# A change to a kernel

A Trainium2 kernel in raw Bass. Each change is traced through the code before it is run; then its result is given, and at the end why.

## The inputs

From the reference program:

~~~python
D_MODEL = 1024
BATCH = 1
SEQ = 256
DEPTH = 2
N_A_LAYERS = DEPTH // 2
N_B_LAYERS = DEPTH - N_A_LAYERS
RET_HEADS = 4
RET_QK_DIM = D_MODEL // RET_HEADS
RET_V_DIM = 2 * RET_QK_DIM
RET_CHUNK = 128
RET_THETA = 10000.0
RET_IN_WIDTH = 2 * RET_HEADS * RET_QK_DIM + 2 * RET_HEADS * RET_V_DIM
DIFF_HEADS = 8
DIFF_HEAD_DIM = D_MODEL // (2 * DIFF_HEADS)
DIFF_V_DIM = 2 * DIFF_HEAD_DIM
ROPE_THETA = 500000.0
ROPE_DIM = DIFF_HEAD_DIM // 4
Q_BLOCK = 128
PEER_HEADS = 8
PEER_N_KEYS = 128
PEER_N_EXPERTS = PEER_N_KEYS * PEER_N_KEYS
PEER_KEY_DIM = 256
PEER_TOPK = 16
PEER_CHUNK = 128
DN_ALPHA = (2 * DEPTH) ** 0.25
DN_BETA = (8 * DEPTH) ** -0.25
LN_EPS = 1e-5
DEPTH_2 = 1
CHUNK = 64
D_A = D_MODEL // 2
N_A = 64
H_A = D_A // N_A
LORA_W = max(32, int(round(1.8 * D_A ** 0.5 / 32)) * 32)
LORA_A = max(32, int(round(1.8 * D_A ** 0.5 / 32)) * 32)
LORA_G = max(32, int(round(0.6 * D_A ** 0.8 / 32)) * 32)
LNX_EPS = 64e-5
D_B = D_MODEL // 2
HD_B = 64
def setup_inputs(seed=0):
    out = dict(first_inputs(seed))
    for name, value in second_inputs(seed + 1).items():
        if name != "x":
            out[name + "_2"] = value
    return out
def setup_inputs(seed=0):
    import zlib
    import numpy as np
    out = dict(_drawn_inputs(seed))
    spreads = {}
    factors = {'diff_subln_g': 6.605,
     'rwkv_w_up_2': 8.0,
     'rwkv_a0_2': 5.395,
     'rwkv_k_k_2': 4.751,
     'rwkv_k_a_2': 3.59,
     'rwkv_lnx_g_2': 4.011,
     'rwkv_lnx_b_2': 8.0,
     'fox_q_norm_2': 7.01,
     'fox_k_norm_2': 7.829,
     'ffn2_norm_2': 3.04}
    for name, (base, spread) in spreads.items():
        noise = np.random.default_rng([zlib.crc32(name.encode()), seed]).standard_normal(out[name].shape)
        drawn = base * np.exp(spread * noise) if base else spread * noise
        out[name] = __import__('jax').numpy.asarray(drawn.astype(out[name].dtype))
    for name, factor in factors.items():
        out[name] = (out[name] * factor).astype(out[name].dtype)
    return out
~~~

## The kernel

This version passes the check below. Parts that the changes do not touch are left out, as marked.

~~~python
import math
from contextlib import ExitStack
import numpy as np
import concourse.bass as bass
from concourse import mybir
F32 = mybir.dt.float32
U32 = mybir.dt.uint32
FR = mybir.dt.float32r
ALU = mybir.AluOpType
ACT = mybir.ActivationFunctionType
AX = mybir.AxisListType.X
T = 256
# ... lines 13 to 23 left out
GATE_TILE = 62
# ... lines 25 to 34 left out
for _name, _w in (("ident", 128), ("iota", 128), ("causal", 256), ("dcos", 16), ("dsin", 16), ("mhalf", 8),
# ... lines 36 to 42 left out
def weight_tiles():
    out = []
    def add(name, idx, by="V"):
        out.append((name, idx, by))
    def peer(l):
        for i in range(16):
            add("peer_q", l * 16 + i)
        for i in range(128):
            add("peer_u", l * 128 + i, "V" if i < 3 else "P")
        for i in range(128):
            add("peer_v", l * 128 + i, "P" if i < 2 else "V")
# ... lines 54 to 88 left out
TILE = {(name, idx): i for i, (name, idx, _) in enumerate(TILES)}
SPLIT = [i for i, (_, _, by) in enumerate(TILES) if by]
NTH = {i: m for m, i in enumerate(SPLIT)}
class Signal:
    def __init__(self, sem):
        self.sem, self.n, self.value = sem, 0, {}
    def done(self, ins, *name):
        ins.then_inc(self.sem, 1)
        self.n += 1
        if name:
            self.value[name] = self.n
# ... lines 100 to 105 left out
    scalar_tensor_tensor = tensor_copy = memset = tensor_reduce = reciprocal = bn_stats = bn_aggr = op
    max = max_index = match_replace = tensor_tensor_scan = dma_start = op
def b3(ap, shape, at):
    return ap.unsqueeze(at).broadcast_to(shape)
def as32(ap):
    return ap.bitcast(F32)
def program(nc, A, out):
    ctx = ExitStack()
    with ctx:
        def sb(name, n):
            return ctx.enter_context(nc.sbuf_tensor(name, [128, n], F32))
        def sem(name):
            return ctx.enter_context(nc.semaphore(name))
        def both(name, n):
            at = -(-nc.sbuf_base // 32) * 32
            t = sb(name, n)
            return t, nc.alloc_sbuf_tensor_at(name + "_r", [128, n], FR, offset=at)
        def sbr(name, n):
            return ctx.enter_context(nc.sbuf_tensor(name, [128, n], FR))
        W, WF = both("W", 32768)
        ring = [sb(f"ring{i}", UNIT) for i in range(NR)]
# ... lines 127 to 133 stand in the diff
        sm = sb("small", 128)[:, :]
        selT = sb("selT", 768)
        oht, ohr = both("oht", 2048)
        xT = xTr[:, :].rearrange("p (c t) -> p c t", c=8)
        x = xt[:, :].rearrange("p (a d) -> p a d", a=2)
        psum = [ctx.enter_context(nc.psum_tensor(f"ps{i}", [128, 512], F32))[:, :] for i in range(8)]
        def C(name, w=None):
            return con[:, CON[name]:CON[name] + (w or CONW[name])]
        ident = C("ident")
        iota = C("iota")
        def pc(name, i=0, rows=slice(0, 128)):
            return col[rows, COLS[name] + i:COLS[name] + i + 1]
        def prow(r, n):
            return A["prow"][r:r + 1, 0:n].broadcast_to([128, n])
        class Area:
            def __init__(self, at=0):
                self.top = at
            def __call__(self, n, at=None):
                if at is not None:
                    self.top = at
                o = self.top
                self.top += n
                assert self.top <= 32768, self.top
                return W[:, o:o + n]
            def parts(self, chunks, at=None):
                if at is not None:
                    self.top = at
                o = self.top
                self(chunks * 512)
                return WF[:, o:o + chunks * 512].rearrange("p (c t) -> p c t", c=chunks)
        mm = Signal(sem("s_matmul"))
        hid = Signal(sem("s_hi"))
        lo_v = Signal(sem("s_lo_vector"))
        lo_p = Signal(sem("s_lo_gpsimd"))
        act = Signal(sem("s_scalar"))
        dve = Signal(sem("s_vector"))
        pool = Signal(sem("s_gpsimd"))
# ... lines 171 to 176 stand in the diff
        def at(signal, *name):
            return signal.sem, 0 if counting[0] else signal.value[name]
        def low(i):
            return at(lo_p if TILES[i][2] == "P" else lo_v, i)
        def arrived(i):
            return s_arrive[i % NR], 16 * (i // NR + 1)
        def loaded(name):
            return load_sem.get(name) or (s_out, 0)
        bank_of, held, before, emptied = {}, [None] * 8, {}, {}
        def ps(*name):
            return psum[bank_of[name]]
        def empties(signal, *name):
            emptied[name] = (signal.sem, signal.n)
        a_ = Area()
        tabs = a_(RT)
        R_CS, R_SC = tabs[:, 0:512], tabs[:, 512:1024]
        R_masks = tabs[:, 1024:].rearrange("p (h n) -> p h n", h=4)
        R_qk = [a_(512) for _ in range(2)]
        R_m1, R_m2, R_sT = a_(512), a_(512), a_(384)
        R_v, R_sg, R_yn = [[a_(512) for _ in range(2)] for _ in range(3)]
        R_st, R_mv, R_rr = a_(12), a_(4), a_(2)
        R_xq = [a_(512) for _ in range(2)]
        R_ygT = a_.parts(16)
        Wv = W[:, :].rearrange("p (a t) -> p a t", t=256)
        a_ = Area(PEER_A0 * 256)
        P_qT = a_(4096).rearrange("p (c t) -> p c t", c=16)
        P_sc = [a_(2048) for _ in range(2)]
        P_scw, P_cand, P_cw, P_s16, P_i16f = a_(2048), a_(2048), a_(256), a_(256), a_(256)
        P_topv, P_ev = a_(128), a_(128)
        P_jf = [a_(128) for _ in range(2)]
        P_ssum, P_rinv = a_(8), a_(8)
        P_picks = [[a_(128) for _ in range(3)] for _ in range(2)]
# ... lines 209 to 215 stand in the diff
        D_nat = [a_(2048).rearrange("p (a d) -> p a d", a=2) for _ in range(3)]
        D_r = [a_(128).rearrange("p (h d) -> p h d", h=16) for _ in range(4)]
        D_qT = a_(2048).rearrange("p (c t) -> p c t", c=8)
        D_kT = a_(2048).rearrange("p (c t) -> p c t", c=8)
        D_o = a_(2048).rearrange("p (a d) -> p a d", a=2)
        D_hd = {}
        for tt in range(2):
            for h0 in (0, 4):
                D_hd[tt, h0] = (a_(512).rearrange("p (m k) -> p m k", m=2), a_(512).rearrange("p (m k) -> p m k", m=2),
                                a_(256), a_(256), a_(2), a_(4))
        D_rr = a_(16).rearrange("p (a h) -> p a h", a=2)
        D_oT = a_.parts(8)
        D_names = ("diff_q", "kv_k", "kv_v")
        a_ = Area()
        F_xs = a_(2048).rearrange("p (a d) -> p a d", a=2)
        F_hid = a_.parts(22)
        F_t1, F_t2, F_t3 = ([oht[:, o:o + 256], oht[:, o + 256:o + 512]] for o in (512, 1024, 1536))
        M_xs = F_xs
        a_ = Area()
        M_BD = [a_(2048).rearrange("p (u n) -> p u n", u=16) for _ in range(5)]
# ... lines 236 to 251 left out
        M_fz = [oht[0:8, 1536:1792], oht[0:8, 1792:2048], selT[0:8, 192:448], selT[0:8, 448:704]]
# ... lines 253 to 265 left out
        M_yP = ohr[:, :].rearrange("p (c t) -> p c t", c=4)
        M_mT = Area().parts(8)
        M_os = oht[:, 0:512].rearrange("p (m k) -> p m k", m=2)
        M_op = oht[:, 512:1024].rearrange("p (m k) -> p m k", m=2)
        M_oaT = oht[:, 1024:1536].rearrange("p (m k) -> p m k", m=2)
# ... lines 271 to 304 left out
        P_ONES = [(GATE_TILE + 8 * j, min(GATE_TILE + 8 * j + 8, PEER_A0 + 40)) for j in range(6)]
        def tensor_program(pe):
# ... lines 307 to 316 left out
            def parts(stage, src, nchunk, among=tuple(range(8)), first=0):
                for c in range(first, nchunk, 2):
                    b = bank(stage, "T", c, among=among)
                    for j in range(2):
                        for tt in range(2):
                            ins = pe.transpose(b[:, j * 256 + tt * 128:j * 256 + tt * 128 + 128], src(tt, c + j), ident)
# ... lines 323 to 417 left out
                        parts(("ret", 3), lambda tt, c: R_yn[tt][:, c * 128:c * 128 + 128], 4)
                mat_out("ret_out", [TILE["ret_out", i] for i in range(16)], lambda k: R_ygT[:, k, :],
                        lambda k: [at(dve, ("ret", k // 4), "Tl", 2)] if k % 4 == 0 else [], ahead=last_head)
            def peer(l):
                pe.wait_ge(*at(dve, "norm", l, 0))
                parts(("peer", l), lambda tt, c: tok3(x, tt, c), 8)
                for i in range(0, 16, 2):
                    mat_t([TILE["peer_q", l * 16 + i + j] for j in range(2)], ("peer", l), "peer_q", l, i, first=i == 0)
                B7 = tuple(range(7))
                mm.done(pe.matmul(bank("peer_iota", l, among=(7,))[:, 0:128], ident, iota, start=True, stop=True), "peer_iota", l)
                pe.wait_ge(*at(dve, "peer_q", l, 14))
                pe.wait_ge(s_keys, 32 * (l + 1))
                for tt in range(2):
                    for g in range(4):
                        b = bank("peer_s", l, tt, g, among=B7)
                        for j in range(4):
                            hp = g * 4 + j
                            o = (hp % 8) * 128
                            ins = pe.matmul(b[:, j * 128:j * 128 + 128], P_qT[:, hp, tt * 128:tt * 128 + 128],
                                            P_keys[:, hp // 8 * UNIT + o:hp // 8 * UNIT + o + 128], start=True, stop=True)
                        mm.done(ins, "peer_s", l, tt, g)
# ... lines 439 to 447 stand in the diff
                        if i == PICK_TILE[tt]:
                            b = bank("peer_pick", l, tt, among=B7)
                            pe.wait_ge(*at(dve, "picks", l, tt))
# ... lines 451 to 456 stand in the diff
                mat_out(("peer_v", l), [TILE["peer_v", l * 128 + i] for i in range(128)], lambda k: P_prep[:, k % 4, :],
                        lambda k: [at(dve, "prep", l, k)])
            def diff():
                pe.wait_ge(*at(dve, "norm", 0, 1))
                parts("diff", lambda tt, c: tok3(x, tt, c), 8)
                for z in range(3):
                    for nb in range(2):
                        for _ in mat_n([TILE[D_names[z], nb * 4 + j] for j in range(4)], "diff", "diff_p", z, nb,
                                       first=z + nb == 0):
                            pass
                pe.wait_ge(*at(dve, "diff_rope"))
                parts("diff_q", lambda tt, c: tok3(D_nat[0], tt, c), 8)
                parts("diff_k", lambda tt, c: tok3(D_nat[1], tt, c), 8)
                for z in ("diff_q", "diff_k"):
                    for c in (4, 6):
                        pe.wait_ge(*(at(dve, z, "Tn", c) if c == 4 else at(act, z, "Tn", c)))
                def heads(tt, h0):
                    s, p, a2, aT, mx, ss = D_hd[tt, h0]
                    own = (tt * 2 + h0 // 4,)
                    for _ in range(tt):
                        yield
                    kw = 128 * (tt + 1)
                    for h in range(h0, h0 + 4):
# ... lines 480 to 490 left out
                        for kb in range(tt + 1):
                            ins = pe.transpose(b[:, kb * 128:kb * 128 + 128], a2[:, kb * 128:kb * 128 + 128], ident)
# ... lines 493 to 513 left out
            def mixer():
# ... lines 515 to 523 left out
                def rwkv():
# ... lines 525 to 531 left out
                    for c in range(0, 4, 2):
                        for name, wt, rows, chunk in (("w_up", M_upt, slice(0, 32), 12), ("a_up", M_upt, slice(32, 64), 12),
                                                      ("g_up", M_gpt, slice(0, 96), 13)):
# ... lines 535 to 581 left out
                    for z, bdm in enumerate((M_bBD, M_kBD)):
                        for g in range(4):
                            b = bank("bdT", z, g, among=RW)
                            for j in range(4):
                                ins = pe.transpose(b[:, j * 128:j * 128 + 128], bdm[:, g * 4 + j, :], ident)
# ... lines 587 to 641 left out
                def fox():
# ... lines 643 to 652 left out
                    for k in range(16):
                        ins = pe.matmul(b[0:8, 0:256], M_wf[:, k // 2 * 8:k // 2 * 8 + 8],
                                        as32(xT[:, k // 2, k % 2 * 256:k % 2 * 256 + 256]), start=k == 0, stop=k == 15)
# ... lines 656 to 668 left out
                    for tt in range(2):
                        kw = 128 * (tt + 1)
                        ob = None
                        for hp in range(4):
                            b = bank("fox_s", tt, hp, among=FX)
                            for m_ in range(2):
                                h = hp * 2 + m_
                                ov = b[:, m_ * 256:m_ * 256 + kw]
                                q = slice(m_ * 64, m_ * 64 + 64)
                                row = ident[0:8, h:h + 1]
# ... lines 679 to 681 left out
                                pe.matmul(ov, row.broadcast_to([8, 128]), M_fz[1][:, 0:kw], start=False, stop=False)
                                ins = pe.matmul(ov, M_fz[0][:, tt * 128:tt * 128 + 128], row.broadcast_to([8, kw]), start=False, stop=True)
# ... lines 684 to 688 left out
                            for m_ in range(2):
                                for kb in range(tt + 1):
                                    ins = pe.transpose(b[:, m_ * 256 + kb * 128:m_ * 256 + kb * 128 + 128],
                                                       M_os[:, m_, kb * 128:kb * 128 + 128], ident)
# ... lines 693 to 733 left out
        def scalar_program(a):
            todo = [0]
            def step(*args, name=(), **kw):
                a.wait_ge(act.sem, act.n)
                act.done(a.activation(*args, **kw), *name)
            def split(i):
                while todo[0] < len(SPLIT) and SPLIT[todo[0]] <= i:
# ... lines 741 to 744 left out
                    hid.done(a.activation(hi[m % NH][:, :], ring[j % NR][:, :], ACT.Copy), j)
                    todo[0] += 1
            def parts(stage, nchunk, dst, gain=None):
                for c in range(0, nchunk, 2):
                    pv = j2(ps(stage, "T", c))
                    a.wait_ge(*at(mm, stage, "T", c))
                    if gain is None:
                        act.done(a.activation(dst[:, c:c + 2, 0:256], pv, ACT.Copy), stage, "Th", c)
                    else:
                        for j in range(2):
                            act.done(a.activation(dst[:, c + j, 0:256], pv[:, j, :], ACT.Identity, scale=pc(gain, c + j)),
                                     stage, "Th", c)
            def natural(stage, nchunk, dst):
                for c in range(2, nchunk, 4):
                    a.wait_ge(*at(mm, stage, "T", c))
                    act.done(a.activation(dst[:, c:c + 2, :], j2(ps(stage, "T", c)), ACT.Copy), stage, "Tn", c)
                    empties(act, stage, "T", c)
            def rms(stage, xs, after):
                for k in range(4):
                    tt, half = k // 2, slice(k % 2 * 512, k % 2 * 512 + 512)
                    a.wait_ge(*at(dve, *after, k))
                    act.done(a.activation(xs[:, tt, half], x[:, tt, half], ACT.Square, accum_out=rs_q[:, tt, k % 2:k % 2 + 1]),
                             "squares", stage)
            def retention():
                parts("x0", 8, xT)
                for h in range(4):
# ... lines 771 to 777 left out
                    for tt in range(2):
                        a.wait_ge(*at(mm, "ret_v", h))
                        act.done(a.activation(R_v[tt], ps("ret_v", h, tt), ACT.Copy), "ret_v", h, tt)
# ... lines 781 to 792 left out
                        parts(("ret", 3), 4, R_ygT[:, 12:16, :])
            def peer(l):
                parts(("peer", l), 8, xT)
                for i in range(16):
                    split(TILE["peer_q", l * 16 + i] + 2)
                for tt in range(2):
                    for g in range(4):
                        a.wait_ge(*at(mm, "peer_s", l, tt, g))
                        act.done(a.activation(P_sc[tt][:, g * 512:g * 512 + 512], ps("peer_s", l, tt, g), ACT.Copy), "peer_s", l, tt, g)
                        empties(act, "peer_s", l, tt, g)
                def gelu(i):
                    a.wait_ge(*at(mm, "peer_u", l, i))
                    b = ps("peer_u", l, i)
                    act.done(a.activation(W[:, i * 256:i * 256 + 512] if i < GATE_TILE else b, b, ACT.Gelu_apprx_tanh), "gelu", l, i)
                    if i < GATE_TILE:
                        empties(act, "peer_u", l, i)
                def prep(k):
                    if k == 0:
                        a.wait_ge(*at(dve, "gated", l, 63))
                    if k == 126:
                        a.wait_ge(*at(dve, "gelu", l, 126))
# ... lines 814 to 819 stand in the diff
                        a.wait_ge(*at(dve, "gate_in", l, exps[i]))
                        act.done(a.activation(P_ev, P_ev, ACT.Exp), "gate_exp", l, exps[i])
# ... lines 822 to 827 stand in the diff
                        n = (t1 - t0) * 2
                        act.done(a.activation(W[:, t0 * 256:t1 * 256].rearrange("p (n i) -> p n i", n=n), b3(iota, [128, n, 128], 1),
                                              ACT.Identity, bias=1.0, scale=0.0), "ones", l)
                prep(0)
                prep(1)
                gelu(126)
                for k in range(128):
                    if k < 126:
                        prep(k + 2)
                    split(TILE["peer_v", l * 128 + k] + 2)
            def softmax(name, s, p, kw, mx, ss):
                a.wait_ge(*at(dve, "max", *name))
                for m in range(2):
                    act.done(a.activation(p[:, m, 0:kw], s[:, m, 0:kw], ACT.Exp, bias=mx[:, m:m + 1], scale=0.125,
                                          accum_out=ss[:, m:m + 1]), "exp", *name)
            def diff():
                parts("diff", 8, xT)
                a.wait_ge(*at(dve, "lam_in"))
                act.done(a.activation(D_ls[:, 2:4], D_ls[:, 0:2], ACT.Exp), "lam")
                for z in range(3):
                    for nb in range(2):
                        for j in range(4):
                            split(TILE[D_names[z], nb * 4 + j] + 2)
                        for tt in range(2):
                            a.wait_ge(*at(mm, "diff_p", z, nb))
                            act.done(a.activation(D_nat[z][:, tt, nb * 512:nb * 512 + 512], ps("diff_p", z, nb, tt), ACT.Copy),
# ... lines 854 to 857 left out
                def heads(tt, h0):
# ... lines 859 to 862 left out
                    for h in range(h0, h0 + 4):
# ... lines 864 to 867 left out
                        act.done(a.activation(aT[:, 0:kw], ps("diff_t", tt, h)[:, 0:kw], ACT.Copy), "diff_aT", tt, h)
# ... lines 869 to 871 left out
                    act.done(a.activation(D_o[:, tt, h0 * 128:h0 * 128 + 512], ps("diff_o", tt, h0), ACT.Copy), "diff_o", tt, h0)
# ... lines 873 to 877 left out
            def ffn(n, after):
                rms(("ffn", n), F_xs, after)
                parts(("ffn", n), 8, xT, f"ffn{n}")
                def cut(i):
                    a.wait_ge(*at(dve, "gated_h", n, i))
                    act.done(a.activation(F_hid[:, i, 0:256], F_t2[i % 2], ACT.Copy), "hidden", n, i)
# ... lines 884 to 895 left out
            def mixer():
# ... lines 897 to 899 left out
                def rwkv():
                    for i in range(7):
# ... lines 902 to 909 left out
                        act.done(a.activation(M_U[i % 2][:, :, 1:257], j2(ps("shift", i)), ACT.Copy), "shift", i)
# ... lines 911 to 917 left out
                    for c in range(0, 4, 2):
# ... lines 919 to 925 left out
                        act.done(a.activation(c4(M_gT)[:, c:c + 2, :], j2(ps("g_up", c)), ACT.Copy), "g_up", c)
# ... lines 927 to 930 left out
                    act.done(a.activation(M_eN, M_Lc, ACT.Exp, scale=-1.0), "decays")
# ... lines 932 to 941 left out
                    for lev in range(5):
                        for gp in (0, 2):
                            for g in (gp, gp + 1):
                                a.wait_ge(*at(mm, "T1", lev, g))
                                act.done(a.activation(h2(M_T1, g), ps("T1", lev, g), ACT.Copy), "T1", lev, g)
# ... lines 947 to 950 left out
                    for g in range(2):
                        a.wait_ge(*at(mm, "Vs", g))
                        act.done(a.activation(M_Vs[:, g * 512:g * 512 + 512], ps("Vs", g), ACT.Copy), "Vs", g)
                        empties(act, "Vs", g)
                        yield
                    for z, bdm in enumerate((M_bBD, M_kBD)):
                        for g in range(4):
                            a.wait_ge(*at(mm, "bdT", z, g))
                            act.done(a.activation(bdm[:, g * 4:g * 4 + 4, :].rearrange("p u n -> p (u n)"), ps("bdT", z, g), ACT.Copy),
# ... lines 960 to 963 left out
                    for n in range(4):
                        yield
                        a.wait_ge(*at(mm, "R", n))
                        act.done(a.activation(M_R.rearrange("p c v -> p (c v)"), ps("R", n)[:, 0:256], ACT.Copy), "R", n)
# ... lines 968 to 970 left out
                        act.done(a.activation(M_SA.rearrange("p c v -> p (c v)"), ps("SA", n)[:, 0:256], ACT.Copy), "SA", n)
                        empties(act, "SA", n)
                        a.wait_ge(*at(mm, "Y", n))
                        act.done(a.activation(Yv[:, :, n, :], ps("Y", n)[:, 0:256].rearrange("p (c v) -> p c v", c=4), ACT.Copy), "Y", n)
# ... lines 975 to 978 left out
                def fox():
                    while "shift" not in res:
                        yield
                    for z in range(3):
# ... lines 983 to 985 left out
                        for tt in range(2):
                            a.wait_ge(*at(mm, "fox_p", z))
                            act.done(a.activation(M_fnat[z][:, tt, :], ps("fox_p", z, tt), ACT.Copy), "fox_p", z, tt)
# ... lines 989 to 994 left out
                    step(M_fz[1], M_fz[1], ACT.Exp, scale=-1.0)
# ... lines 996 to 1003 left out
                    for tt in range(2):
                        kw = 128 * (tt + 1)
                        for hp in range(4):
# ... lines 1007 to 1012 left out
                            act.done(a.activation(M_oaT[:, :, 0:kw], ps("fox_t", tt, hp).rearrange("p (m k) -> p m k", m=2)[:, :, 0:kw],
                                                  ACT.Copy), "fox_aT", tt, hp)
# ... lines 1015 to 1017 left out
                        act.done(a.activation(o[:, tt, :], ps("fox_o", tt), ACT.Copy), "fox_o", tt)
# ... lines 1019 to 1040 left out
                for g in range(2):
                    a.wait_ge(*at(dve, "y", g))
                    act.done(a.activation(M_yP[:, 2 * g:2 * g + 2, 0:256], c4(M_yT)[:, 2 * g:2 * g + 2, :], ACT.Copy), "yP", g)
# ... lines 1044 to 1056 left out
        def vector_program(v):
            todo = [0]
            def step(fn, *args, name=()):
                if dve.n:
                    v.wait_ge(dve.sem, dve.n)
                dve.done(fn(*args), *name)
            def tt_(out, a, b, op, name=()):
                step(v.tensor_tensor, out, a, b, op, name=name)
# ... lines 1065 to 1073 left out
            def split(i):
                while todo[0] < len(SPLIT) and SPLIT[todo[0]] <= i:
                    m, j = todo[0], SPLIT[todo[0]]
                    if TILES[j][2] == "V":
                        v.wait_ge(*at(hid, j))
                        lo_v.done(v.tensor_tensor(lo[m % NH][:, :], ring[j % NR][:, :], as32(hi[m % NH][:, :]), ALU.subtract), j)
                    todo[0] += 1
            def parts(stage, nchunk, dst, gain=None):
                for c in range(0, nchunk, 2):
                    pv = j2(ps(stage, "T", c))
                    v.wait_ge(*at(act, stage, "Th", c))
                    if gain is None:
                        tt_(dst[:, c:c + 2, 256:512], pv, as32(dst[:, c:c + 2, 0:256]), ALU.subtract, name=(stage, "Tl", c))
                    else:
                        for j in range(2):
                            stt_(dst[:, c + j, 256:512], pv[:, j, :], pc(gain, c + j), as32(dst[:, c + j, 0:256]),
                                 ALU.mult, ALU.subtract, name=(stage, "Tl", c))
# ... lines 1091 to 1096 left out
            def rsqrt(outp, inp, scale, eps, *name):
                ts_(outp, inp, scale, eps, ALU.mult, ALU.add, name=("var", *name))
                v.wait_ge(*at(pool, "rsqrt", *name))
            def layer_norm(src, l, i):
# ... lines 1101 to 1110 left out
                for tt in range(2):
                    stt_(x[:, tt, :], x[:, tt, :], rs_mv[:, tt, 0:1], gbt[:, 0:1024], ALU.subtract, ALU.mult)
                v.wait_ge(*at(pool, "rsqrt", "ln", l, i))
                for tt in range(2):
                    for half in range(2):
                        xv, bv = x[:, tt, half * 512:half * 512 + 512], gbt[:, 1024 + half * 512:1536 + half * 512]
                        stt_(xv, xv, rs_r[:, tt:tt + 1], bv, ALU.mult, ALU.add, name=("norm", l, i, tt * 2 + half))
# ... lines 1118 to 1124 left out
            def retention():
                parts("x0", 8, xT)
                for h in range(4):
                    for z in range(2):
# ... lines 1129 to 1137 left out
                        tt_(R_qk[z][:, 0:256], R_m1[:, 0:256], R_m1[:, 256:512], ALU.subtract)
# ... lines 1139 to 1153 left out
                    for tt in range(2):
                        ts_(R_yn[tt], ps("ret_y", h, tt), R_mv[:, tt * 2:tt * 2 + 1], R_rr[:, tt:tt + 1], ALU.subtract, ALU.mult)
# ... lines 1156 to 1163 left out
            def topk(l):
                def picked(tt):
                    v.wait_ge(*at(mm, "peer_pick", l, tt))
                    b = ps("peer_pick", l, tt)
                    step(v.tensor_copy, sv3[:, :, tt * 128:tt * 128 + 128], b[:, 0:384].rearrange("p (z t) -> p z t", z=3),
                         name=("picked", l, tt))
                    empties(dve, "peer_pick", l, tt)
                for tt in range(2):
# ... lines 1172 to 1183 left out
                    if tt:
                        picked(0)
# ... lines 1186 to 1188 left out
                    tt_(cd, b3(sv[:, :, 0, :], [128, 8, 16, 16], 3), b3(sv[:, :, 1, :], [128, 8, 16, 16], 2), ALU.add)
# ... lines 1190 to 1199 left out
                    tt_(e3, tv, tv[:, :, 0:1].broadcast_to([128, 8, 16]), ALU.subtract, name=("gate_in", l, tt))
                    for z in range(2):
# ... lines 1202 to 1205 left out
                        step(v.tensor_copy, P_jf[z], P_ju)
                        eq = P_cand.rearrange("p (k j) -> p k j", j=16)
                        tt_(eq, b3(P_jf[z], [128, 128, 16], 2), b3(iota[:, 0:16], [128, 128, 16], 1), ALU.is_equal)
                        eh = P_cand.rearrange("p (h k j) -> p h k j", h=8, k=16)
                        tt_(eh, eh, b3(iv[:, :, z, :], [128, 8, 16, 16], 2), ALU.mult)
                        red_(P_picks[tt][z], eq, ALU.add)
                    v.wait_ge(*at(act, "gate_exp", l, tt))
                    red_(P_ssum, e3, ALU.add)
                    step(v.reciprocal, P_rinv, P_ssum)
                    tt_(P_picks[tt][2].rearrange("p (h k) -> p h k", h=8), e3, b3(P_rinv, [128, 8, 16], 2), ALU.mult,
                        name=("picks", l, tt))
                picked(1)
            def peer(l):
                parts(("peer", l), 8, xT)
                for i in range(16):
                    split(TILE["peer_q", l * 16 + i] + 2)
                    if i % 2:
                        v.wait_ge(*at(mm, "peer_q", l, i - 1))
                        step(v.tensor_copy, P_qT[:, i - 1:i + 1, :], j2(ps("peer_q", l, i - 1)), name=("peer_q", l, i - 1))
                        empties(dve, "peer_q", l, i - 1)
# ... lines 1226 to 1245 stand in the diff
                    step(v.tensor_tensor, wi, wi, ps("peer_u", l, i), ALU.mult, name=("gelu", l, i))
                    empties(dve, "peer_u", l, i)
                def prep(k):
                    v.wait_ge(*at(act, "prep", l, k))
                    hi_part = P_prep[:, k % 4, :]
# ... lines 1251 to 1265 stand in the diff
                prep(0)
                prep(1)
                weigh(124)
                weigh(126)
                for k in range(128):
# ... lines 1271 to 1276 stand in the diff
                tt_(s[:, :, 0:kw], pt.rearrange("p (m k) -> p m k", m=2)[:, :, 0:kw], b3(mask, [128, 2, kw], 1), ALU.add)
                empties(dve, *name)
                red_(mx, s[:, :, 0:kw], ALU.max)
            def diff():
                parts("diff", 8, xT)
                v.wait_ge(*loaded("diff"))
                lv = D_lamt.rearrange("p (a b n) -> p a b n", a=2, b=2)
                lp = D_lp.rearrange("p (a n) -> p a n", a=2)
                tt_(lp, lv[:, :, 0, :], lv[:, :, 1, :], ALU.mult)
                red_(D_ls[:, 0:2], lp, ALU.add, name=("lam_in",))
                v.wait_ge(*at(act, "lam"))
                tt_(D_ls[:, 4:5], D_ls[:, 3:4], D_ls[:, 2:3], ALU.subtract)
                ts_(D_ls[:, 5:6], D_ls[:, 4:5], -LAM_INIT, None, ALU.add)
                nlam = D_ls[:, 5:6]
                for z in range(3):
                    for nb in range(2):
                        for j in range(4):
                            split(TILE[D_names[z], nb * 4 + j] + 2)
                v.wait_ge(*at(act, "diff_p", 1, 1, 1))
                r = D_r
                for z in range(2):
                    for tt in range(2):
                        w = D_nat[z][:, tt, :].rearrange("p (h d) -> p h d", h=16)
                        x1, x2 = w[:, :, 0:8], w[:, :, 8:16]
                        c = b3(C("dcos")[:, tt * 8:tt * 8 + 8], [128, 16, 8], 1)
                        s = b3(C("dsin")[:, tt * 8:tt * 8 + 8], [128, 16, 8], 1)
# ... lines 1303 to 1306 left out
                        tt_(x1, r[0], r[1], ALU.subtract)
# ... lines 1308 to 1337 left out
                for tt in range(2):
                    ov = D_o[:, tt, :].rearrange("p (h d) -> p h d", h=8)
                    tt_(ov, ov, b3(D_rr[:, tt, :], [128, 8, 128], 2), ALU.mult)
                    stt_(ov, ov, 1.0 - LAM_INIT, b3(D_sub, [128, 8, 128], 1), ALU.mult, ALU.mult, name=("diff_norm",))
# ... lines 1342 to 1345 left out
            def ffn(n):
                rms(("ffn", n), F_xs)
                parts(("ffn", n), 8, xT, f"ffn{n}")
                def cut(i):
                    v.wait_ge(*at(act, "hidden", n, i))
                    tt_(F_hid[:, i, 256:512], F_t2[i % 2], as32(F_hid[:, i, 0:256]), ALU.subtract, name=("hidden", n, i))
# ... lines 1352 to 1369 left out
            def mixer():
# ... lines 1371 to 1378 left out
                def mm4(m):
                    return b3(m, [128, 4, 128], 1)
                def mm8(m):
                    return b3(M_mkp[:, m * 64:m * 64 + 64], [128, 8, 64], 1)
                def flat(z):
                    return z.rearrange("p c t -> p (c t)")
                def rwkv():
                    for i in range(7):
# ... lines 1387 to 1390 left out
                        tt_(M_dif, u[:, :, 0:256], u[:, :, 1:257], ALU.subtract)
# ... lines 1392 to 1401 left out
                    tt_(M_eP, M_Lc, M_lgd, ALU.subtract, name=("decay",))
# ... lines 1403 to 1415 left out
                    for c in range(4):
                        ts_(c4(M_kk)[:, c, :], c4(M_av)[:, c, :], 1.0, pc("ka", c), ALU.subtract, ALU.mult)
# ... lines 1418 to 1438 left out
                    for g in range(4):
# ... lines 1440 to 1447 left out
                        tt_(v4(g4(M_X, g)), v4(g4(M_X, g)), mm4(ident), ALU.add)
                        tt_(v8(g4(M_XT, g)), v8(g4(M_LT, g)), mm8(3), ALU.mult)
                        tt_(v4(g4(M_XT, g)), v4(g4(M_XT, g)), mm4(ident), ALU.add)
# ... lines 1451 to 1486 left out
                    for g in range(2):
                        half = slice(g * 512, g * 512 + 512)
# ... lines 1489 to 1494 left out
                        tt_(M_yT[:, half], M_yT[:, half], M_bon[:, half], ALU.add)
                        tt_(M_yT[:, half], M_yT[:, half], M_gT[:, half], ALU.mult, name=("y", g))
                y4 = M_Y.rearrange("p (c n v) -> p n c v", c=4, n=4)
                def centre(n):
# ... lines 1499 to 1503 left out
                    tt_(y, y, b3(mu, [128, 4, 64], 2), ALU.subtract)
# ... lines 1505 to 1507 left out
                def spread(n):
                    y, va = y4[:, n], sm[:, 80 + n * 4:84 + n * 4]
                    v.wait_ge(*at(pool, "rsqrt", "lnx", n))
                    for h in range(2):
                        q = slice(h * 64, h * 64 + 64)
                        bd = M_aBD[q, :, h * 64:h * 64 + 64].rearrange("p (c n) v -> p n c v", n=4)[:, n]
                        tt_(bd, y[q], b3(va[q], [64, 4, 64], 2), ALU.mult, name=("yn", n))
                def fox():
                    sqf = oht[:, 0:512].rearrange("p (h d) -> p h d", h=8)
# ... lines 1517 to 1519 left out
                    for z in range(3):
# ... lines 1521 to 1523 left out
                        if z < 2:
                            for tt in range(2):
# ... lines 1526 to 1530 left out
                                tt_(nv, nv, b3(rr, [128, 8, 64], 2), ALU.mult)
                                yield
                                v.wait_ge(*loaded("fox"))
                                tt_(nv, nv, b3(M_nrm[:, z * 64:z * 64 + 64], [128, 8, 64], 1), ALU.mult, name=("fox_qk", z, tt))
                    v.wait_ge(*at(mm, "fox_f"))
                    ts_(M_fz[0], ps("fox_f")[0:8, 0:256], pc("fb", 0, slice(0, 8)), None, ALU.add, name=("fox_f",))
# ... lines 1537 to 1540 left out
                    tt_(M_fz[0], M_fz[0], M_fz[1], ALU.subtract)
# ... lines 1542 to 1551 left out
                    for tt in range(2):
                        kw = 128 * (tt + 1)
                        mask = C("causal")[:, 256 - kw:256]
                        for hp in range(4):
# ... lines 1556 to 1563 left out
                            tt_(M_os[:, :, 0:kw], M_op[:, :, 0:kw], b3(M_oss[:, 2:4], [128, 2, kw], 2), ALU.mult, name=("fox_a", tt, hp))
# ... lines 1565 to 1581 left out
                for g in range(2):
                    v.wait_ge(*at(act, "yP", g))
                    tt_(M_yP[:, 2 * g:2 * g + 2, 256:512], c4(M_yT)[:, 2 * g:2 * g + 2, :], as32(M_yP[:, 2 * g:2 * g + 2, 0:256]),
                        ALU.subtract, name=("yP", g))
# ... lines 1586 to 1619 left out
        def gpsimd_program(p):
            todo = [0]
            def load(name, pairs, first=()):
                if name not in load_sem:
                    load_sem[name] = (sem(f"s_load{len(load_sem)}"), 16 * len(pairs))
# ... lines 1625 to 1631 left out
            def split(i):
                while todo[0] < len(SPLIT) and SPLIT[todo[0]] <= i:
                    m, j = todo[0], SPLIT[todo[0]]
                    if TILES[j][2] == "P":
                        p.wait_ge(*at(hid, j))
                        lo_p.done(p.tensor_tensor(lo[m % NH][:, :], ring[j % NR][:, :], as32(hi[m % NH][:, :]), ALU.subtract), j)
                    todo[0] += 1
            def power(v, *name):
# ... lines 1640 to 1642 left out
                pool.done(p.tensor_tensor(v, v, mh.broadcast_to(shape) if len(shape) == 2 else b3(mh, shape, 1), ALU.pow),
                          "rsqrt", *name)
            def peer(l):
                for i in range(128):
                    split(TILE["peer_u", l * 128 + i] + 2)
                gains(l, 1, mm, "peer_u", l, 126)
# ... lines 1649 to 1698 left out
            n = CONW["ident"]
# ... lines 1700 to 1702 left out
            for h in range(4):
                power(R_rr, "ret", h)
            gains(0, 0, act, "ret_g", 3, 1)
            power(rs_r, "ln", 0, 0)
            peer(0)
            load("diff", [(D_lamt, prow(12, 256)), (D_sub, prow(11, 128))], [at(dve, "norm", 0, 1)])
            gains(1, 0, mm, "diff_p", 2, 1)
            power(D_rr, "diff")
            power(rs_r, "ln", 1, 0)
            peer(1)
            power(rs_r, "rms", ("ffn", 1))
            power(rs_r, "rms", "mix")
            load("lora", [(M_upt[0:64, :], A["wup"]), (M_gpt[0:96, :], A["gup"])])
            load("fox", [(M_nrm[:, 0:64], prow(9, 64)), (M_nrm[:, 64:128], prow(10, 64)), (M_wf, A["in_f"])])
            p.wait_ge(*at(dve, "mix", "Tl", 6))
            for i in range(5):
                pool.done(p.memset(M_BD[i], 0.0), "zero_bd")
            weave([mixer_rwkv(), mixer_fox(), mixer_gates()])
            power(rs_r, "rms", ("ffn", 2))
            load("final", [(gbt[:, 0:1024], prow(8, 1024))], [at(dve, "ffn", 2)])
# ... lines 1723 to 1728 stand in the diff
            for i, (name, idx, _) in enumerate(TILES):
                if i >= NR:
                    j = i - NR
                    sp.wait_ge(*(low(j) if TILES[j][2] else at(mm, "eaten", j)))
                sp.dma_start(ring[i % NR][:, :], A[name][idx]).then_inc(s_arrive[i % NR], 16)
                if name == "peer_q" and idx % 16 == 6:
                    l = idx // 16
# ... lines 1736 to 1741 stand in the diff
        for count in (tensor_program, scalar_program, vector_program, gpsimd_program):
            count(Counting())
        counting[0] = False
        for signal in (mm, hid, lo_v, lo_p, act, dve, pool):
            signal.n = 0
        held[:] = [None] * 8
        block = ctx.enter_context(nc.Block())
        block.sync(sync_program)
        block.gpsimd(gpsimd_program)
        block.scalar(scalar_program)
        block.vector(vector_program)
        block.tensor(tensor_program)
def tiles_t(w):
    n = w.shape[1]
    return w.reshape(8, 128, n // 128, 128).transpose(2, 1, 0, 3).reshape(n // 128, 128, UNIT)
def tiles_n(w):
    n = w.shape[1]
    return w.reshape(4, 2, 128, n // 512, 512).transpose(3, 0, 2, 1, 4).reshape(n // 128, 128, UNIT)
def tiles_o(w):
    return w.reshape(w.shape[0] // 128, 128, UNIT)
def constants():
# ... lines 1763 to 1767 left out
    put("ident", np.eye(128, dtype=f))
# ... lines 1769 to 1808 left out
def layout(v):
# ... lines 1810 to 1858 left out
    return {
# ... lines 1860 to 1863 left out
        "peer_u": np.concatenate([tiles_t(v["peer_u"][l].T)
                                  for l in range(2)]),
        "peer_v": np.concatenate([tiles_o(v["peer_v"][l]) for l in range(2)]),
# ... lines 1867 to 1888 left out
~~~

## The check

Each version is built for the chip and then run in the instruction-level simulator with its race detector on. The run must end, and the outputs must be finite and agree with the reference within bounds. A version can fail by a data race, a semaphore race, a deadlock, NaN or inf, wrong values, a read of memory that it has not written, or a refusal by the build. The simulator fills memory that was never written with NaN and refuses most reads of bytes that still belong to an earlier tile.

## Change 1, to the kernel above

~~~diff
--- before.py
+++ after.py
@@ -127,7 +127,8 @@
         hi = [sbr(f"hi{i}", UNIT) for i in range(NH)]
         lo = [sbr(f"lo{i}", UNIT) for i in range(NH)]
         xTt, xTr = both("xT", 4096)
-        xt = sb("x", 2048)
+        xt, xr = both("x", 2048)
+        ght, ghr = both("gate_hi", 256)
         gbt = xTt[:, 0:2048]
         con = sb("con", NCON)
         col = sb("col", NCOL)
@@ -171,6 +172,7 @@
         s_arrive = [sem(f"s_weight{i}") for i in range(NR)]
         s_keys = sem("s_keys")
         s_first = sem("s_first")
+        s_aside = sem("s_aside")
         s_out = sem("s_out")
         load_sem = {}
         counting = [True]
@@ -209,7 +211,8 @@
         P_i16u, P_posu, P_ju = a_(256).bitcast(U32), a_(128).bitcast(U32), a_(128).bitcast(U32)
         P_keys = W[:, 0:2 * UNIT]
         sv3 = selT[:, :].rearrange("p (z t) -> p z t", z=3)
-        P_oh = [oht[:, q * 1024:q * 1024 + 1024].rearrange("p (s z n) -> p s z n", s=4, z=2) for q in range(2)]
+        P_oh = [z[:, 0:1024].rearrange("p (z s n) -> p z s n", z=2, s=4) for z in (ohr, xr)]
+        P_gh, P_gl = [[z[:, o:o + 512].rearrange("p (s n) -> p s n", s=4) for z in (ohr, xr)] for o in (1024, 1536)]
         P_prep = ohr[:, :].rearrange("p (s t) -> p s t", s=4)
         a_ = Area()
         D_lamt, D_lp, D_ls, D_sub = a_(256), a_(128), a_(8), a_(128)
@@ -439,9 +442,12 @@
                 def gate(g):
                     b = bank("peer_g", l, g, among=B7)
                     pe.wait_ge(*at(dve, "hot", l, g))
+                    pe.wait_ge(*at(act, "hot_hi", l, g))
+                    q = g % 2
                     for s in range(4):
-                        hot = P_oh[g % 2]
-                        ins = pe.matmul(b[:, s * 128:s * 128 + 128], hot[:, s, 1, :], hot[:, s, 0, :], start=True, stop=True)
+                        o = b[:, s * 128:s * 128 + 128]
+                        pe.matmul(o, P_oh[q][:, 1, s, :], P_gh[q][:, s, :], start=True, stop=False)
+                        ins = pe.matmul(o, P_oh[q][:, 1, s, :], P_gl[q][:, s, :], start=False, stop=True)
                     mm.done(ins, "peer_g", l, g)
                 for i in range(0, 128, 2):
                     for tt in range(2):
@@ -451,6 +457,9 @@
                             for z in range(3):
                                 ins = pe.transpose(b[:, z * 128:z * 128 + 128], P_picks[tt][z], ident)
                             mm.done(ins, "peer_pick", l, tt)
+                    if i == GATE_TILE - 2:
+                        pe.wait_ge(*at(dve, "gate_lo", l))
+                        mm.done(pe.matmul(ps("peer_iota", l)[:, 128:384], ident, sv3[:, 2, :], start=True, stop=True), "peer_gate_lo", l)
                     g = i - GATE_TILE
                     mat_t([TILE["peer_u", l * 128 + i + j] for j in range(2)], None, "peer_u", l, i, among=B7,
                           behind=(lambda j: gate(g + j)) if 0 <= g < 64 else None)
@@ -814,6 +823,12 @@
                     if k >= 4:
                         a.wait_ge(*at(mm, "eaten", TILE["peer_v", l * 128 + k - 4]))
                     act.done(a.activation(P_prep[:, k % 4, 0:256], Wv[:, k, :], ACT.Copy), "prep", l, k)
+                def hot_hi(g):
+                    a.wait_ge(*at(dve, "hot_eq", l, g))
+                    for s in range(4):
+                        tk = g * 4 + s
+                        act.done(a.activation(P_gh[g % 2][:, s, :], as32(P_oh[g % 2][:, 0, s, :]), ACT.Copy, scale=ght[:, tk:tk + 1]),
+                                 "hot_hi", l, g)
                 exps = {EXP_TILE[tt]: tt for tt in range(2)}
                 for i in range(128):
                     if i in exps:
@@ -822,6 +837,11 @@
                     split(TILE["peer_u", l * 128 + i] + 2)
                     if i % 2 == 0 and i:
                         gelu(i - 2)
+                    if i == GATE_TILE - 3:
+                        a.wait_ge(*at(dve, "picked", l, 1))
+                        act.done(a.activation(ghr[:, :], sv3[:, 2, :], ACT.Copy), "gate_hi", l)
+                    if 0 <= i - GATE_TILE < 64:
+                        hot_hi(i - GATE_TILE)
                     if 42 <= i < 54 and i % 2:
                         t0, t1 = P_ONES[(i - 43) // 2]
                         a.wait_ge(*at(dve, "sixteen", l, 1))
@@ -1226,20 +1246,25 @@
                 split(TILE["peer_u", l * 128 + 2])
                 topk(l)
                 step(v.memset, W[:, P_ONES[-1][1] * 256:], 1.0)
+                v.wait_ge(*at(act, "gate_hi", l))
+                tt_(sv3[:, 2, :], sv3[:, 2, :], ght[:, :], ALU.subtract, name=("gate_lo", l))
                 io = ps("peer_iota", l)[:, 0:128]
+                gl = ps("peer_iota", l)[:, 128:384]
                 def one_hots(g):
-                    hot = P_oh[g % 2]
                     if g < 2:
-                        v.wait_ge(*at(dve, "picked", l, 1))
                         v.wait_ge(*at(mm, "peer_iota", l))
+                        v.wait_ge(s_aside, 128 * l + 64)
                     else:
                         v.wait_ge(*at(mm, "peer_g", l, g - 2))
-                    dve.done(v.tensor_tensor(hot[:, :, 0, :], b3(io, [128, 4, 128], 1),
-                                             b3(sv3[:, 0, g * 4:g * 4 + 4], [128, 4, 128], 2), ALU.is_equal))
-                    for s in range(4):
-                        tk = g * 4 + s
-                        dve.done(v.tensor_scalar(hot[:, s, 1, :], io, sv3[:, 1, tk:tk + 1], sv3[:, 2, tk:tk + 1],
-                                                 ALU.is_equal, ALU.mult), "hot", l, g)
+                    dve.done(v.tensor_tensor(P_oh[g % 2], io.unsqueeze(1).unsqueeze(1).broadcast_to([128, 2, 4, 128]),
+                                             sv3[:, 0:2, g * 4:g * 4 + 4].unsqueeze(3).broadcast_to([128, 2, 4, 128]), ALU.is_equal),
+                             "hot_eq", l, g)
+                def hot_lo(g):
+                    if g < 2:
+                        v.wait_ge(*at(mm, "peer_gate_lo", l))
+                    v.wait_ge(*at(dve, "hot_eq", l, g))
+                    dve.done(v.tensor_tensor(P_gl[g % 2], as32(P_oh[g % 2][:, 0]), b3(gl[:, g * 4:g * 4 + 4], [128, 4, 128], 2), ALU.mult),
+                             "hot", l, g)
                 def weigh(i):
                     v.wait_ge(*at(act, "gelu", l, i))
                     wi = W[:, i * 256:i * 256 + 512]
@@ -1251,15 +1276,19 @@
                     dve.done(v.tensor_tensor(hi_part[:, 256:512], Wv[:, k, :], as32(hi_part[:, 0:256]), ALU.subtract), "prep", l, k)
                 one_hots(0)
                 one_hots(1)
+                hot_lo(0)
+                hot_lo(1)
                 v.wait_ge(*at(act, "ones", l))
                 v.wait_ge(*at(act, "gelu", l, GATE_TILE - 2))
                 for g in range(64):
                     wg = Wv[:, :, g * 4:g * 4 + 4]
                     v.wait_ge(*at(mm, "peer_g", l, g))
+                    if g < 62:
+                        one_hots(g + 2)
                     step(v.tensor_tensor, wg, wg, ps("peer_g", l, g).rearrange("p (s a) -> p a s", s=4), ALU.mult, name=("gated", l, g))
                     empties(dve, "peer_g", l, g)
                     if g < 62:
-                        one_hots(g + 2)
+                        hot_lo(g + 2)
                     if g % 2 == 0 and g:
                         weigh(GATE_TILE + g - 2)
                 empties(dve, "peer_iota", l)
@@ -1271,6 +1300,7 @@
                     if k < 126:
                         prep(k + 2)
                     split(TILE["peer_v", l * 128 + k] + 2)
+                v.wait_ge(s_aside, 128 * l + 128)
                 layer_norm(("peer_v", l), l, 1)
             def softmax_in(name, pt, s, kw, mask, mx):
                 v.wait_ge(*at(mm, *name))
@@ -1723,6 +1753,9 @@
             power(rs_r, "rms", "last")
         def sync_program(sp):
             n = CONW["ident"]
+            def aside(quarter):
+                tt, half = quarter // 2, slice(quarter % 2 * 512, quarter % 2 * 512 + 512)
+                return out[tt * 128:tt * 128 + 128, half], x[:, tt, half]
             sp.dma_start(con[:, 0:n], A["con"][:, 0:n]).then_inc(s_first, 16)
             for tt in range(2):
                 sp.dma_start(x[:, tt, :], A["x"][tt * 128:tt * 128 + 128, :]).then_inc(s_first, 16)
@@ -1736,6 +1769,13 @@
                     sp.wait_ge(*at(mm, "eaten", TILE[("diff_out", 7) if l else ("ret_out", 15)]))
                     for j in range(2):
                         sp.dma_start(P_keys[:, j * UNIT:j * UNIT + UNIT], A["peer_k"][l * 2 + j]).then_inc(s_keys, 16)
+                if name == "peer_u" and idx % 128 in (2, 4, 6, 8):
+                    quarter = idx % 128 // 2 - 1
+                    sp.dma_start(*aside(quarter)).then_inc(s_aside, 16)
+                if name == "peer_v" and idx % 128 in (2, 4, 6, 8):
+                    quarter = idx % 128 // 2 - 1
+                    sp.wait_ge(*at(mm, "peer_g", idx // 128, 63))
+                    sp.dma_start(*reversed(aside(quarter))).then_inc(s_aside, 16)
             sp.wait_ge(*at(dve, "final"))
             sp.dma_start(out.rearrange("(a p) d -> p a d", p=128), x).then_inc(s_out, 16)
             sp.wait_ge(s_out, 16)
~~~

### Trace

1. The diff in order.
 - `x` becomes `xt, xr`, one 8 KiB buffer with two names. `ght, ghr` add 1 KiB.
 - A semaphore `s_aside` is added.
 - `P_oh`, `P_gh`, `P_gl` are float32r views over `ohr` (q=0) and `xr` (q=1).
 - `gate` runs two matmuls per token, and also waits on `hot_hi`.
 - At PE trip `GATE_TILE - 2` = 60, a matmul writes columns 128:384 of the `peer_iota` bank.
 - ACT gains `hot_hi` and, at trip 59, `gate_hi`.
 - DVE gains `gate_lo` and `hot_lo`; `one_hots` becomes one instruction and moves earlier in the loop.
 - DVE waits on `s_aside` before `layer_norm`.
 - SP saves `x` to `out` in four quarters and loads it back.

2. Views and shapes. `P_oh[q]` takes words 0:1024, `P_gh[q]` 1024:1536, `P_gl[q]` 1536:2048. All are disjoint inside 2048 words. The one-hot instruction has shape [128,2,4,128], and its picks operand is `sv3[:, 0:2, g*4:g*4+4]`, last 252:256 at g=63. Both matmul operands are float32r. No index overruns.

3. Is `x` complete when SP saves it? At `peer_u` 2 there is no explicit norm wait, only the ring wait `low(j)` with j = i - NR. The value of NR is left out. W takes 128 KiB, and `xT`, `x`, `oht`, `selT` another 35 KiB, out of about 208 KiB usable. With 4 KiB ring tiles next to `hi` and `lo`, NR must be well below 16. So j is a `peer_q` tile beyond the two-tile lookahead, and DVE subtracts it after `parts(("peer", l), 8, xT)`, whose steps wait for earlier `dve` counts, the norms included. The save is ordered after the norms.

4. `s_aside` counts. Layer 0: four saves give 64, four restores 128. Layer 1: 192 and 256. The waits are `128 * l + 64` and `128 * l + 128`. Can a restore help satisfy the wait for 64? SP waits for `peer_g` 63 before restoring, and that depends on `one_hots(0)`, which waited for 64. Each wait needs the full sum, so partial DMA increments cannot satisfy it early. The next layer's saves follow the `layer_norm` that waited for 128.

5. Restore against readers of `xr`. The last PE reader is gate 63. Its completion is `peer_g` 63, and it waited for `hot` and `hot_hi` of 63, so DVE and ACT reads are finished too. `out` is read back only after the saves landed, through the same chain. DVE then waits for all restores before `layer_norm`. The buffer swap holds.

6. Does the restore block the weight stream into a cycle? SP issues the `peer_v` 2 tile and only then waits for `peer_g` 63. Gates 62 and 63 run behind `peer_u` 124 and 125. ACT and Pool splits at the end of the `peer_u` loop reach two tiles further, to `peer_v` 1, already issued. Nothing before gate 63 needs `peer_v` 3. No cycle.

7. First trips. ACT trip 59 waits for `picked` 1 and writes `ghr`. DVE waits for that and subtracts in place. PE trip 60 waits for `gate_lo`. `PICK_TILE` is left out; a value up to 60 keeps this acyclic, since trip 60 does the pick before the new wait. ACT trip 62 does `gelu(60)`, then `hot_hi(0)`, which waits for `hot_eq` 0; PE gate 0 waits for both halves. Trip 64 does `gelu(62)` before `hot_hi(2)`, which needs `peer_g` 0. DVE trip g=2 has `weigh(62)`, served by that gelu. The last `hot_hi(63)` is at ACT trip 125. No cycle from printed lines.

8. Slot reuse. `hot_eq` g waits for `peer_g` g-2; `hot_hi` g waits for `hot_eq` g; `hot_lo` g does too. PE waits for both. So at g=2, overwriting slot 0 follows both matmul sets of gate 0. `prep(0)` on ACT waits for `gated` 63, after gate 63. These close. `ght` is written at trip 59 and read by the same engine only after a DVE wait that follows `gate_hi`.

9. The shared bank. `bank("peer_iota", l, among=(7,))` is bank 7: iota in columns 0:128, then the new write `ps("peer_iota", l)[:, 128:384]`. Data of iota survives the `start=True`, since the Trainium skill's PSUM page says only bits, not data, are cleared over the bank. So values are safe in that sense.

10. Who else touches bank 7 at that moment? DVE order is `gate_lo`, `one_hots(0)`, `one_hots(1)`, `hot_lo(0)`. `one_hots(0)` reads `io = ps("peer_iota", l)[:, 0:128]`, all 128 partitions. Its waits are `at(mm, "peer_iota", l)`, satisfied long before, and `s_aside` at 64·(2l+1). `one_hots(1)` has the same waits. Neither waits for `peer_gate_lo`; that wait stands only in `hot_lo`: `v.wait_ge(*at(mm, "peer_gate_lo", l))`.

11. Could PE be the side that waits? Its only new wait before that matmul is `pe.wait_ge(*at(dve, "gate_lo", l))`, and `gate_lo` is incremented just before `one_hots(0)`. So that increment releases the PE write while DVE proceeds to read the same bank. PE could only be held back by its own earlier work, trips up to 58, which depends on no one-hot. Gate 0, which does wait for `hot`, comes after trip 60.

12. Do disjoint columns excuse it? The Trainium skill's PSUM page states that a TensorE write and a VectorE access in one bank and quadrant collide even at disjoint columns, and calls for guarding by bank × quadrant. The fp32 matmul streams 256 columns, and each DVE one-hot covers 1024 elements per partition, so overlap is easy. Before the change nothing wrote bank 7 after iota until it was emptied. This one stays open: a PSUM bank conflict.

13. Later accesses. From `hot_lo(0)` on, all `io` and `gl` reads follow `peer_gate_lo` in DVE order, so only `one_hots(0)` and `one_hots(1)` are exposed, in both layers. `peer_u` and `peer_g` banks come from `B7`, away from bank 7.

14. Remaining legality. `ACT.Copy` with a [128,1] SBUF scale is an ordinary ACTIVATE operand form on the skill's account. DVE takes at most one PSUM tensor input in each new instruction. Numerically, hi plus lo times an exact one-hot rebuilds the gate.

15. Weighing. The save and restore, the slot cycle and the wait graph close. The unordered pair in bank 7, the gate-low matmul against the first two one-hot reads, is the only fault found, and the release by `gate_lo` makes overlap likely on the usual schedule. The forecast is a data race by bank conflict; the remaining doubt is whether PE's arrival at trip 60 separates the two in the simulated run, and whether disjoint columns of a bank are reported.

Verdict before the run: it fails with a data race (chance of passing: 27 in 100).

### Result

The version read memory that it had not written, or went out of bounds.

~~~text
RuntimeError: Attempt to read data for sbuf tensor gate_hi (id: 22) accessed memory that's potentially conflicting with
  - gate_hi_r_52 (line 122, 
~~~

## Trying a fix

The message, cut after "line 122", says that a read through `gate_hi` met bytes conflicting with `gate_hi_r_52`. `both("gate_hi", 256)` lays two tensors on one address. ACT writes `ghr[:, :]`, so the bytes belong to the float32r tensor. DVE's `gate_lo` subtraction then reads `ght[:, :]`, and `hot_hi` would read `ght[:, tk:tk + 1]`. The allocation line set this off. Waits cannot cure it: both reads must name the writer, as `as32(hi...)` does. One float32r tensor read through `as32` leaves no second name; reads of `P_oh` already use that form. Separately, steps 10 to 12 found `one_hots(0)` and `one_hots(1)` unordered against the bank 7 matmul; their wait must count `peer_gate_lo`, which follows `peer_iota` on the same semaphore.

~~~diff
--- before.py
+++ after.py
@@ -129,5 +129,5 @@
         xTt, xTr = both("xT", 4096)
         xt, xr = both("x", 2048)
-        ght, ghr = both("gate_hi", 256)
+        ghr = sbr("gate_hi", 256)
         gbt = xTt[:, 0:2048]
         con = sb("con", NCON)
@@ -828,5 +828,5 @@
                     for s in range(4):
                         tk = g * 4 + s
-                        act.done(a.activation(P_gh[g % 2][:, s, :], as32(P_oh[g % 2][:, 0, s, :]), ACT.Copy, scale=ght[:, tk:tk + 1]),
+                        act.done(a.activation(P_gh[g % 2][:, s, :], as32(P_oh[g % 2][:, 0, s, :]), ACT.Copy, scale=as32(ghr[:, tk:tk + 1])),
                                  "hot_hi", l, g)
                 exps = {EXP_TILE[tt]: tt for tt in range(2)}
@@ -1248,10 +1248,10 @@
                 step(v.memset, W[:, P_ONES[-1][1] * 256:], 1.0)
                 v.wait_ge(*at(act, "gate_hi", l))
-                tt_(sv3[:, 2, :], sv3[:, 2, :], ght[:, :], ALU.subtract, name=("gate_lo", l))
+                tt_(sv3[:, 2, :], sv3[:, 2, :], as32(ghr[:, :]), ALU.subtract, name=("gate_lo", l))
                 io = ps("peer_iota", l)[:, 0:128]
                 gl = ps("peer_iota", l)[:, 128:384]
                 def one_hots(g):
                     if g < 2:
-                        v.wait_ge(*at(mm, "peer_iota", l))
+                        v.wait_ge(*at(mm, "peer_gate_lo", l))
                         v.wait_ge(s_aside, 128 * l + 64)
                     else:
~~~

Every read of the high gate now names the tensor that ACT wrote, at the same size. The earlier `peer_gate_lo` wait orders bank 7 and adds no cycle: PE trip 60 needs `gate_lo` but no one-hot, and ACT first waits for `hot_eq` at trip 62. SBUF use does not grow. What remains is a fault hidden so far in the save and restore of `x` through `out`, which likely rests on the ring size, or in the precision of the split gate. Chance of passing: 77 in 100.

The patched version passed the check.

The pass confirms that the ownership refusal is gone and that no other fault was reported; the patched version was not run on a chip. The renamed reads leave addresses, bytes and their waits as they were. The earlier `peer_gate_lo` wait does change order: it closes the bank 7 overlap, giving up any overlap of the first two one-hots with that matmul, and leaves the wait in `hot_lo` redundant. No run tested it alone.

## Why change 1 failed

The message refuses a read through `gate_hi` over bytes that belong to `gate_hi_r_52`, the name under which ACT wrote them. With the pass after the renaming, this bears out the rule, which holds for most reads: bytes are to be read through the tensor that wrote them, and a bitcast of that tensor counts as it. Before the change there was no such buffer; the one-hots took the gate from `sv3`, written and read under one name. On a chip the address and 4-byte contents are identical and `at(act, "gate_hi", l)` orders DVE's read, so only the checker objects to this.

The trace in hindsight. Step 8 went wrong: "`ght` is written at trip 59 and read by the same engine only after a DVE wait that follows `gate_hi`." The write goes through `ghr`. Only order was tested, and the two names were taken as one tensor. Step 2 likewise checked the extents of the new views and not under which name bytes are written and read. Neighbouring new code shows the safe form: `as32(P_oh[g % 2][:, 0, s, :])`.

Steps 10 to 12 hold: the code leaves the `peer_gate_lo` matmul and the first two one-hots unordered in one bank, and the Trainium skill's PSUM page supports the hazard on a chip. The failing run names no such race. The patched version orders the pair, so whether the checker would have reported it is not known. Step 15's "only fault found" was too narrow, and its forecast of a data race is not the failure that the run reported.

To carry over. When a change adds a buffer with two tensor names over the same bytes, list for each name its writer and its readers; most reads under one name of a value written under the other are refused here even when semaphores order them, while a bitcast of the written tensor passes.
